# Final layer's closing PLE gate, residual add and last RMSNorm for token tile 1, reworked into column parts, with the output store split across queues

A Trainium2 kernel in raw Bass, reviewed for correctness before it was run.

## The reference

~~~python
import jax, jax.numpy as jnp
from jax import lax
import numpy as np
D_MODEL = 1024
BATCH = 1
SEQ = 256
DEPTH = 2
D_PLE = 256
HEAD_DIM = 64
FOX_WIDTH = D_MODEL // 2
FOX_HEADS = FOX_WIDTH // HEAD_DIM
HGRN_WIDTH = D_MODEL // 2
HGRN_HEADS = HGRN_WIDTH // HEAD_DIM
HGRN_KEY_DIM = HEAD_DIM
HGRN_VAL_DIM = HEAD_DIM
D_MIX = FOX_WIDTH + HGRN_WIDTH
IN_SPLIT_SIZES = (FOX_WIDTH, FOX_WIDTH, FOX_WIDTH, FOX_HEADS, HGRN_WIDTH, HGRN_WIDTH, HGRN_WIDTH, HGRN_WIDTH)
D_IN = sum(IN_SPLIT_SIZES)
IN_SPLIT_IDX = tuple(int(v) for v in np.cumsum(IN_SPLIT_SIZES)[:-1])
Q_BLOCK = 128
CHUNK = 64
D_FF = 2816
N_EXPERTS = 8
TOP_K = 2
D_EXPERT = 3584
N_DENSE = (DEPTH + 1) // 2
N_MOE = DEPTH // 2
EPS = 1e-6
kernel_name = "hybrid_fox_hgrn2_moe_ple_trunk"
def rmsnorm(x, gain):
    xf = x.astype(jnp.float32)
    y = xf * lax.rsqrt(jnp.mean(xf * xf, axis=-1, keepdims=True) + EPS)
    return (y * gain.astype(jnp.float32)).astype(x.dtype)
def head_rmsnorm(x, gain, n_heads):
    b, s, w = x.shape
    xh = x.reshape(b, s, n_heads, w // n_heads)
    return rmsnorm(xh, gain.reshape(n_heads, w // n_heads)).reshape(b, s, w)
def forgetting_attention(q, k, v, fgate_logit, fgate_bias):
    b, s, _ = q.shape
    h, dh = FOX_HEADS, HEAD_DIM
    q = q.reshape(b, s, h, dh)
    k = k.reshape(b, s, h, dh)
    v = v.reshape(b, s, h, dh)
    log_f = jax.nn.log_sigmoid(fgate_logit.astype(jnp.float32) + fgate_bias.astype(jnp.float32))
    c = jnp.cumsum(log_f, axis=1).transpose(0, 2, 1)
    nb = s // Q_BLOCK
    q_blocks = q.reshape(b, nb, Q_BLOCK, h, dh).transpose(1, 0, 3, 2, 4)
    c_blocks = c.reshape(b, h, nb, Q_BLOCK).transpose(2, 0, 1, 3)
    starts = jnp.arange(nb, dtype=jnp.int32) * Q_BLOCK
    k_pos = jnp.arange(s, dtype=jnp.int32)
    scale = dh ** -0.5
    def attend_block(args):
        q_blk, c_blk, start = args
        logits = jnp.einsum('bhqd,bkhd->bhqk', q_blk, k, preferred_element_type=jnp.float32) * scale
        logits = logits + c_blk[..., None] - c[:, :, None, :]
        q_pos = start + jnp.arange(Q_BLOCK, dtype=jnp.int32)
        causal = k_pos[None, :] <= q_pos[:, None]
        probs = jax.nn.softmax(jnp.where(causal, logits, -jnp.inf), axis=-1)
        return jnp.einsum('bhqk,bkhd->bqhd', probs.astype(v.dtype), v)
    out = lax.map(attend_block, (q_blocks, c_blocks, starts))
    return out.transpose(1, 0, 2, 3, 4).reshape(b, s, h * dh)
def hgrn2_recurrence(q, f_logit, i_in, lower_bound):
    b, s, _ = q.shape
    h, dk, dv = HGRN_HEADS, HGRN_KEY_DIM, HGRN_VAL_DIM
    f32 = jnp.float32
    lb = lower_bound.astype(f32).reshape(h, dk)
    log_f = jnp.logaddexp(jnp.log(lb), jnp.log1p(-lb) + jax.nn.log_sigmoid(f_logit.astype(f32).reshape(b, s, h, dk)))
    key = -jnp.expm1(log_f)
    nc = s // CHUNK
    def to_chunks(a, d):
        return a.reshape(b, nc, CHUNK, h, d).transpose(1, 0, 3, 2, 4)
    q_c = to_chunks(q.astype(f32), dk)
    k_c = to_chunks(key, dk)
    v_c = to_chunks(i_in.astype(f32), dv)
    b_c = jnp.cumsum(to_chunks(log_f, dk), axis=3)
    causal = jnp.tril(jnp.ones((CHUNK, CHUNK), dtype=bool))[:, :, None]
    def chunk_step(state, inp):
        q_t, k_t, v_t, b_t = inp
        decay = jnp.exp(jnp.where(causal, b_t[:, :, :, None, :] - b_t[:, :, None, :, :], -jnp.inf))
        scores = jnp.einsum('bhtd,bhsd,bhtsd->bhts', q_t, k_t, decay)
        out = jnp.einsum('bhts,bhsv->bhtv', scores, v_t) + jnp.einsum('bhtd,bhdv->bhtv', q_t * jnp.exp(b_t), state)
        b_end = b_t[:, :, -1:, :]
        new_state = jnp.exp(b_end[:, :, 0, :])[..., None] * state + jnp.einsum('bhsd,bhsv->bhdv', k_t * jnp.exp(b_end - b_t), v_t)
        return new_state, out
    state0 = jnp.zeros((b, h, dk, dv), f32)
    _, o = lax.scan(chunk_step, state0, (q_c, k_c, v_c, b_c))
    return o.transpose(1, 0, 3, 2, 4).reshape(b, s, h * dv).astype(q.dtype)
def swiglu(u, w_gate, w_up, w_down):
    return (jax.nn.silu(u @ w_gate) * (u @ w_up)) @ w_down
def moe_swiglu(u, w_router, w_gate, w_up, w_down):
    b, s, d = u.shape
    t = u.reshape(b * s, d)
    logits = jnp.dot(t, w_router, preferred_element_type=jnp.float32)
    top_logit, top_idx = lax.top_k(logits, TOP_K)
    top_w = jax.nn.softmax(top_logit, axis=-1)
    gate = jnp.einsum('tk,tke->te', top_w, jax.nn.one_hot(top_idx, N_EXPERTS, dtype=jnp.float32)).astype(u.dtype)
    out = jnp.zeros_like(t)
    for e in range(N_EXPERTS):
        out = out + gate[:, e:e + 1] * swiglu(t, w_gate[e], w_up[e], w_down[e])
    return out.reshape(b, s, d)
def setup_inputs(seed: int = 0) -> dict:
    key = jax.random.key(seed)
    ks = jax.random.split(key, 21)
    def nrm(k, shape, scale):
        return jax.random.normal(k, shape, jnp.float32) * scale
    def gain(k, shape):
        return 1.0 + nrm(k, shape, 0.02)
    return {
        'x': nrm(ks[0], (BATCH, SEQ, D_MODEL), 1.0),
        'p': nrm(ks[1], (DEPTH, BATCH, SEQ, D_PLE), 1.0),
        'w_in': nrm(ks[2], (DEPTH, D_MODEL, D_IN), D_MODEL ** -0.5),
        'fox_gate_bias': 2.0 + nrm(ks[3], (DEPTH, FOX_HEADS), 0.5),
        'fox_out_gain': gain(ks[4], (DEPTH, FOX_WIDTH)),
        'hgrn_lb_logits': nrm(ks[5], (DEPTH, HGRN_WIDTH), 0.1),
        'hgrn_out_gain': gain(ks[6], (DEPTH, HGRN_WIDTH)),
        'w_out': nrm(ks[7], (DEPTH, D_MIX, D_MODEL), D_MIX ** -0.5),
        'mix_norm_gain': gain(ks[8], (DEPTH, D_MODEL)),
        'ffn_norm_gain': gain(ks[9], (DEPTH, D_MODEL)),
        'ple_norm_gain': gain(ks[10], (DEPTH, D_MODEL)),
        'w_ffn_gate': nrm(ks[11], (N_DENSE, D_MODEL, D_FF), D_MODEL ** -0.5),
        'w_ffn_up': nrm(ks[12], (N_DENSE, D_MODEL, D_FF), D_MODEL ** -0.5),
        'w_ffn_down': nrm(ks[13], (N_DENSE, D_FF, D_MODEL), D_FF ** -0.5),
        'w_router': nrm(ks[14], (N_MOE, D_MODEL, N_EXPERTS), D_MODEL ** -0.5),
        'w_exp_gate': nrm(ks[15], (N_MOE, N_EXPERTS, D_MODEL, D_EXPERT), D_MODEL ** -0.5),
        'w_exp_up': nrm(ks[16], (N_MOE, N_EXPERTS, D_MODEL, D_EXPERT), D_MODEL ** -0.5),
        'w_exp_down': nrm(ks[17], (N_MOE, N_EXPERTS, D_EXPERT, D_MODEL), D_EXPERT ** -0.5),
        'w_ple': nrm(ks[18], (DEPTH, D_PLE, D_MODEL), D_PLE ** -0.5),
        'w_ple_gate': nrm(ks[19], (DEPTH, D_MODEL, D_MODEL), D_MODEL ** -0.5),
        'final_norm_gain': gain(ks[20], (D_MODEL,)),
    }
def reference(x, p, w_in, fox_gate_bias, fox_out_gain, hgrn_lb_logits, hgrn_out_gain, w_out, mix_norm_gain, ffn_norm_gain, ple_norm_gain, w_ffn_gate, w_ffn_up, w_ffn_down, w_router, w_exp_gate, w_exp_up, w_exp_down, w_ple, w_ple_gate, final_norm_gain):
    lb_cum = jnp.cumsum(jax.nn.softmax(hgrn_lb_logits.astype(jnp.float32), axis=0), axis=0)
    lower_bounds = lb_cum - lb_cum[0:1]
    h = x
    for i in range(DEPTH):
        u = rmsnorm(h, mix_norm_gain[i])
        z = u @ w_in[i]
        fq, fk, fv, fg, hq, hf, hi, hg = jnp.split(z, IN_SPLIT_IDX, axis=-1)
        a_out = head_rmsnorm(forgetting_attention(fq, fk, fv, fg, fox_gate_bias[i]), fox_out_gain[i], FOX_HEADS)
        r_out = head_rmsnorm(hgrn2_recurrence(hq, hf, hi, lower_bounds[i]), hgrn_out_gain[i], HGRN_HEADS) * jax.nn.silu(hg)
        h = h + jnp.concatenate([a_out, r_out], axis=-1) @ w_out[i]
        u = rmsnorm(h, ffn_norm_gain[i])
        j = i // 2
        if i % 2 == 0:
            h = h + swiglu(u, w_ffn_gate[j], w_ffn_up[j], w_ffn_down[j])
        else:
            h = h + moe_swiglu(u, w_router[j], w_exp_gate[j], w_exp_up[j], w_exp_down[j])
        u = rmsnorm(h, ple_norm_gain[i])
        h = h + (p[i] @ w_ple[i]) * jax.nn.sigmoid(u @ w_ple_gate[i])
    return rmsnorm(h, final_norm_gain)
_drawn_inputs = setup_inputs
def setup_inputs(seed=0):
    import zlib
    import numpy as np
    out = dict(_drawn_inputs(seed))
    spreads = {}
    factors = {'hgrn_out_gain': 4.846,
     'ple_norm_gain': 40.115,
     'final_norm_gain': 25.621,
     'ffn_norm_gain': 2.877,
     'fox_out_gain': 2.723}
    for name, (base, spread) in spreads.items():
        noise = np.random.default_rng([zlib.crc32(name.encode()), seed]).standard_normal(out[name].shape)
        drawn = base * np.exp(spread * noise) if base else spread * noise
        out[name] = __import__('jax').numpy.asarray(drawn.astype(out[name].dtype))
    for name, factor in factors.items():
        out[name] = (out[name] * factor).astype(out[name].dtype)
    return out
~~~

## The kernel before

This version passed the check below.

Parts that the change does not touch are left out, as marked.

~~~python
from contextlib import ExitStack
import concourse.bass as bass
from concourse import mybir
P = 128
DEPTH = 2
SEQ = 256
TT = SEQ // P
D = 1024
KT = D // P
DPLE = 256
PKT = DPLE // P
HD = 64
NH = 8
W = NH * HD
NP = NH // 2
DIN = 7 * W + NH
DFF = 2816
NE = 8
DEX = 3584
NC = 512
HALF = KT // 2
CHUNK = HALF * NC
RAW = 7
SPLIT = 6
LEAD = 4
FFR = (DFF + NC - 1) // NC
EXR = DEX // NC
OVER = (2 * SEQ) // (P + 1)
ITEMS = NE + OVER
EPS = 1e-6
NEG = -1.0e30
LEVELS = [1, 2, 4, 8, 16, 32, 64]
NL = len(LEVELS) + 1
STEPS = len(LEVELS) + 3
ALU = mybir.AluOpType
ACT = mybir.ActivationFunctionType
# ... lines 37 to 40 left out
AX = mybir.AxisListType.X
COL = dict(fq=0, fk=W, fv=2 * W, fg=3 * W, hq=3 * W + NH, hf=4 * W + NH, hi=5 * W + NH, hg=6 * W + NH)
IN_ORDER = ["hg", "hf", "hq", "fq", "fk", "hi", "fv"]
OUT_ORDER = [(1, 1), (0, 1), (0, 0), (1, 0)]
IN_TRANSPOSED = ["hf", "fq", "fk", "hq"]
ROW_NORM = lambda k: (k % 3) * DEPTH * KT + (k // 3) * KT
ROW_FOX = 3 * DEPTH * KT
ROW_HGRN = ROW_FOX + DEPTH * NP
ROW_LB = ROW_HGRN + DEPTH * NP
EXP_ORDER = [("g", 0, 0), ("g", 0, 1), ("u", 0, 0), ("u", 0, 1)]
# ... lines 51 to 54 left out
EXP_LOADS = len(EXP_ORDER)
# ... lines 56 to 76 left out
QUARTERS = [(0, 0), (0, 1), (1, 0), (1, 1)]
STATIC = static_chunks()
NSTATIC = len(STATIC)
TAIL = ple_chunks(1)
TURN_NORM = [0, 2, 3, 4, 6, 7]
TURN_MIX = [1, 5]
MOE_NORM = 4
# ... lines 84 to 91 left out
def trunk(nc, x, p, w_in, fox_gate_bias, fox_out_gain, hgrn_lb_logits, hgrn_out_gain, w_out,
# ... lines 93 to 95 left out
    with ctx:
        def sb(name, shape, dt=F32):
            return ctx.enter_context(nc.sbuf_tensor(name, shape, dt))
        def sem(name):
            return ctx.enter_context(nc.semaphore(name))
# ... lines 101 to 182 left out
        gainrow = region(8192, D)
        uTeh, uTel = uTh[:, :, 0:P], uTl[:, :, 0:P]
        exhT = [[hTr[:, i, r * NC:(r + 1) * NC].rearrange("p (c n) -> p c n", c=4) for i in range(2)] for r in range(2)]
        fgain = region(9216, D)
        fout = region(1024, TT, D)
        psum = [ctx.enter_context(nc.psum_tensor(f"bank{i}", [P, NC], F32)) for i in range(8)]
        def bank(b, *shape):
            if len(shape) == 2:
                return psum[b][:, 0:shape[0] * shape[1]].rearrange("p (a b) -> p a b", a=shape[0])
            return psum[b][:, :]
        at = [0]
        tok = nc.dram_tensor("tok", [SEQ, D], F32).ap()
        ybuf = nc.dram_tensor("ybuf", [2 * SEQ + P, D], F32).ap()
        def stat(n):
            v = small[:, at[0]:at[0] + n]
            at[0] += n
            return v
        ssq, ms, ry, rt = stat(TT), stat(TT), stat(TT), stat(TT)
        nmax = stat(2 * NH)
        rsum = stat(2 * NH)
        hm, hy, ht = stat(4 * NH), stat(4 * NH), stat(4 * NH)
        lba, lbb, lbc = stat(2 * NP), stat(2 * NP), stat(NP)
        logit, top, topf = stat(2 * NE), stat(2 * NE), stat(2 * NE)
        topi = small[:, at[0]:at[0] + 2 * NE].bitcast(U32)
        at[0] += 2 * NE
        oh1, oh2, selected = stat(2 * NE), stat(2 * NE), stat(2 * NE)
        gdiff, gexp, g1, g2 = stat(TT), stat(TT), stat(TT), stat(TT)
        table = stat(5 * NE).rearrange("p (a b) -> p a b", a=5)
        tprod = stat(5 * NE).rearrange("p (a b) -> p a b", a=5)
        items = stat(5 * (ITEMS + 1)).rearrange("p (a b) -> p a b", a=5)
        over, nover, hot = stat(NE), stat(NE), stat(NE)
        iitem = stat(4)
        row_of, spare, row_sb, unused, idle = stat(TT), stat(1), stat(1), stat(1), stat(1)
        get_row, put_row = (small[:, at[0] + k:at[0] + k + 1].bitcast(U32) for k in range(2))
        at[0] += 2
        assert at[0] <= 512
        filled = sems("filled", RAW)
# ... lines 220 to 241 left out
        NN = 3 * DEPTH + 1
# ... lines 243 to 263 left out
        cross_ready = sems("cross_ready", DEPTH)
        logits = sems("logits", DEPTH)
        nmax_ready = sems("nmax_ready", DEPTH)
        probs_ready = sems("probs_ready", DEPTH)
        pT_psum = sems("pT_psum", DEPTH)
        pT_ready = sems("pT_ready", DEPTH)
        hgrn_o = sems("hgrn_o", DEPTH)
        fox_o = sems("fox_o", DEPTH)
        hsq, hms, hln, hry = (sems(n, DEPTH) for n in ("hsq", "hms", "hln", "hry"))
        mix_ready = sems("mix_ready", DEPTH)
        ffsil, ffh_ready, ffT_ps, ffT_hi, ffT_ready = (sem(n) for n in ("ffsil", "ffh_ready", "ffT_ps", "ffT_hi", "ffT_ready"))
        pT_ps, pT_hi, pT_rd, ple_sig = (sems(n, DEPTH) for n in ("ppT_psum", "ppT_hi", "ppT_ready", "ple_sig"))
        rlog, rdiff, rexp, sel_count, ranks, table_ready = (sem(n) for n in ("rlog", "rdiff", "rexp", "sel_count", "ranks", "table_ready"))
        sel_ready, row_ps, get_ready, put_ready, xT_ps, euh_ready, eul_ready = (sem(n) for n in (
            "sel_ready", "row_ps", "get_ready", "put_ready", "xT_ps", "euh_ready", "eul_ready"))
        exsil, exh_ready, exT_ps, exT_hi, exT_ready = (sem(n) for n in ("exsil", "exh_ready", "exT_ps", "exT_hi", "exT_ready"))
        y_ready, hacc, mchain = (sem(n) for n in ("y_ready", "hacc", "mchain"))
        out_ready = sem("out_ready")
        first_slots = sem("first_slots")
        def rows_of(w2, k0, nk, c0, n):
            return w2[k0 * P:(k0 + nk) * P, c0:c0 + n].rearrange("(k p) n -> p k n", p=P)
        def source(key):
            kind, l, c, hf = key
            if kind == "in" and c in IN_TRANSPOSED:
                return rows_of(w_in[l], 0, KT, COL[c] + hf * NC // 2, NC // 2)
            if kind == "in":
                return rows_of(w_in[l], hf * HALF, HALF, COL[c], NC)
            if kind == "out":
                return rows_of(w_out[l], hf * HALF, HALF, c * NC, NC)
            if kind in ("fg", "fu"):
                w = (w_ffn_gate if kind == "fg" else w_ffn_up)[0]
                if ff_halves(c) == 1:
                    return rows_of(w, 0, KT, c * NC, NC // 2)
                return rows_of(w, hf * HALF, HALF, c * NC, NC)
            if kind == "fd":
                return rows_of(w_ffn_down[0], 4 * c + 2 * hf, 2, 0, D)
            if kind == "pe":
# ... lines 301 to 310 left out
        def _(sp):
            for t in range(TT):
                sp.dma_start(h[:, t, :], x[0, t * P:(t + 1) * P, :]).then_inc(x_in[t], 16)
            for n, key in enumerate(STATIC):
                src = source(key)
                if n == RAW:
                    sp.wait_ge(gates_zeroed, 2)
                    for c0 in (0, HD):
                        sp.dma_start(wfg[:, :, c0:c0 + NH], rows_of(w_in[0], 0, KT, COL["fg"], NH)).then_inc(wfg_in[0], 16)
                    with nc.allow_non_contiguous_dma(reason="a few gate biases, one per partition"):
                        for c0 in (0, HD):
                            sp.dma_start(bias[c0:c0 + NH, :], fox_gate_bias.rearrange("l h -> h l")).then_inc(small_in, 16)
                    sp.dma_start(wr[:, :, :], w_router[0].rearrange("(k p) e -> p k e", p=P)).then_inc(small_in, 16)
                if n >= RAW:
                    sp.wait_ge(consumed, n - RAW + 1)
                sp.dma_start(as_k(raw[:, n % RAW, :], src.shape[1]), src).then_inc(filled[n % RAW], 16)
            def expert(i, e):
                for n, (kind, r, hf) in enumerate(EXP_ORDER):
                    sp.wait_ge(consumed, i * EXP_LOADS + (NSTATIC + n - RAW + 1))
                    if kind == "d":
                        r0 = r * NC + hf * 2 * P
# ... lines 332 to 334 left out
                        src = w[0, bass.ds(e, 1), hf * HALF * P:(hf + 1) * HALF * P, r * NC:(r + 1) * NC]
                    s = (NSTATIC + n) % RAW
                    sp.dma_start(as_k(raw[:, s, :], 2 if kind == "d" else HALF),
                                 src.rearrange("a (k p) n -> p (a k) n", p=P)).then_inc(filled[s], 16)
            with sp.Fori(0, NE - 1) as i:
                expert(i, i)
            sp.wait_ge(table_ready, 1)
            n_items = sp.value_load(item_expert[0:1, ITEMS:ITEMS + 1], min_val=NE, max_val=ITEMS)
            with sp.Fori(NE - 1, n_items) as i:
                expert(i, sp.value_load(item_expert[0:1, bass.ds(i, 1)], min_val=0, max_val=NE - 1))
            for k, key in enumerate(TAIL):
                src = source(key)
                sp.wait_ge(consumed, n_items * EXP_LOADS + (NSTATIC - RAW + k + 1))
                sp.dma_start(as_k(raw[:, (NSTATIC + k) % RAW, :], src.shape[1]), src).then_inc(filled[(NSTATIC + k) % RAW], 16)
            sp.wait_ge(scattered, n_items * 16 + 16)
            for t in range(TT):
                rows2 = ybuf[t * 2 * P:(t + 1) * 2 * P, :]
                sp.dma_start(back[t], rows2.rearrange("(p k) n -> p k n", k=2)).then_inc(yb_in[t], 16)
            for t in range(TT):
                sp.wait_ge(out_ready, t + 1)
                sp.dma_start(out[0, t * P:(t + 1) * P, :], fout[:, t, :]).then_inc(stored, 16)
            sp.wait_ge(stored, 16 * TT)
        @block.gpsimd
        def _(pool):
            nc.gpsimd.memset(rows[:, :], 0.0).then_inc(rows_zeroed, 1)
            nc.gpsimd.memset(eps[:, :], EPS).then_inc(eps_ready, 1)
            nc.gpsimd.memset(ident[:, :], 0.0).then_inc(ident_zeroed, 1)
            pool.wait_ge(ident_zeroed, 1)
            nc.gpsimd.affine_select(out=ident[:, :], in_=ident[:, :], compare_op=ALU.not_equal, fill=1.0,
                                    base=0, pattern=[[-1, P]], channel_multiplier=1).then_inc(ident_ready, 1)
            nc.gpsimd.memset(wfg[:, :, :], 0.0).then_inc(gates_zeroed, 1)
            nc.gpsimd.memset(bias[:, :], 0.0).then_inc(gates_zeroed, 1)
            for t in (masks, before, pick):
                v = t[:, :, :] if len(t.shape) == 3 else t[:, :]
                nc.gpsimd.memset(v, 0.0).then_inc(zeroed, 1)
            nc.gpsimd.memset(causal[:, :], 0.0).then_inc(zeroed, 1)
            nc.gpsimd.memset(ones[:, :], 1.0).then_inc(zeroed, 1)
            nc.gpsimd.memset(scores[:, :, :, :], 0.0).then_inc(zeroed, 1)
            nc.gpsimd.iota(iota[:, :], pattern=[[1, P]], base=0, channel_multiplier=0,
                           allow_small_or_imprecise_dtypes=True).then_inc(consts, 1)
# ... lines 375 to 403 left out
            def fetch(i, turns):
                pool.wait_ge(pool_turn, turns)
                pool.wait_ge(get_ready, i + 1)
                nc.gpsimd.tensor_tensor(idle, spare, spare, ALU.add).then_inc(pool_turn, 1)
                nc.gpsimd.indirect_dma_start(xg, None, tok, bass.IndirectOffsetOnAxis(ap=get_row, axis=0)).then_inc(xg_in, 16)
            pool.wait_ge(un_ready, MOE_NORM * TT + 2)
            nc.gpsimd.dma_start(tok[P:2 * P, :], un[:, 1, :]).then_inc(scattered, 16)
            pool.wait_ge(tok_in, 16)
            pool.wait_ge(scattered, 16)
# ... lines 413 to 417 left out
            with pool.Fori(0, n_items) as i:
# ... lines 419 to 421 left out
                pool.wait_ge(y_ready, i * 2 + 4)
                nc.gpsimd.tensor_tensor(idle, spare, spare, ALU.add).then_inc(pool_turn, 1)
                nc.gpsimd.indirect_dma_start(ybuf, bass.IndirectOffsetOnAxis(ap=put_row, axis=0), ysb, None).then_inc(scattered, 16)
        @block.scalar
        def _(act):
            act.wait_ge(rows_zeroed, 1)
            for k, g in enumerate((mix_norm_gain, ffn_norm_gain, ple_norm_gain)):
                r0 = k * DEPTH * KT
                act.dma_start(rows[r0:r0 + DEPTH * KT, :], g.rearrange("l (k p) -> (l k) p", p=P)).then_inc(vec_in, 16)
            for r0, g in ((ROW_FOX, fox_out_gain), (ROW_HGRN, hgrn_out_gain), (ROW_LB, hgrn_lb_logits)):
                act.dma_start(rows[r0:r0 + DEPTH * NP, :], g.rearrange("l (k p) -> (l k) p", p=P)).then_inc(vec_in, 16)
            nc.scalar.preload_act_table(ACT.Sqrt)
            def load_wfg(l):
                src = rows_of(w_in[l], 0, KT, COL["fg"], NH)
                for c0 in (0, HD):
                    act.dma_start(wfg[:, :, c0:c0 + NH], src).then_inc(wfg_in[l], 16)
            def load_p(l):
                act.dma_start(pn[:, :, :], p[l, 0].rearrange("(t p) d -> p t d", p=P)).then_inc(p_in[l], 16)
            def norm(k, t):
                nc.scalar.activation(un[:, t, :], h[:, t, :], ACT.Square, accum_out=ssq[:, t:t + 1]).then_inc(sq_done, 1)
                act.wait_ge(sq_done, k * TT + t + 1)
                nc.scalar.activation(ry[:, t:t + 1], ssq[:, t:t + 1], ACT.Sqrt, bias=eps[:, :], scale=1.0 / D).then_inc(ry_ready, 1)
            ahead = [0]
            def hi_upto(m):
# ... lines 446 to 452 left out
            def hi_parts(turn, t):
                for q in range(2):
                    act.wait_ge(tmp_ready, 4 * turn + 2 * t + q + 1)
                    s = slice(t * P, (t + 1) * P)
                    nc.scalar.activation(uTh[:, 4 * q:4 * q + 4, s], uT[:, 4 * q:4 * q + 4, s], ACT.Copy).then_inc(uh_ready, 1)
            def unit_exp(l, u):
                act.wait_ge(nmax_ready[l], u + 1)
# ... lines 460 to 463 left out
                for i, hd in enumerate(heads):
                    c = t * NH + hd
                    nc.scalar.activation(probs[u % 2][:, i * n:(i + 1) * n], bank(SBANK[u])[:, i * n:(i + 1) * n], ACT.Exp,
                                         bias=nmax[:, c:c + 1], accum_out=rsum[:, c:c + 1]).then_inc(probs_ready[l], 1)
            def pT_out(l, u):
                act.wait_ge(pT_psum[l], u + 1)
                nc.scalar.activation(probsT[u], bank(SBANK[u], 4, P), ACT.Copy).then_inc(pT_ready[l], 1)
            def head_square(l, j, b, ready, count):
                act.wait_ge(ready, count)
                nc.scalar.activation(sq[:, j % 2, :], bank(b), ACT.Square, scale=HD ** -0.5).then_inc(hsq[l], 1)
            def head_root(l, j):
                c = slice(j * NH, (j + 1) * NH)
                act.wait_ge(hms[l], j + 1)
                nc.scalar.activation(hy[:, c], hm[:, c], ACT.Ln).then_inc(hln[l], 1)
                act.wait_ge(hln[l], j + 1)
                nc.scalar.activation(hy[:, c], hy[:, c], ACT.Exp, scale=-0.5).then_inc(hry[l], 1)
            def head_hi(l, j):
                half, t = 1 - j // 2, j % 2
                act.wait_ge(tmp_ready, 4 * TURN_MIX[l] + j + 1)
                s = (slice(None), slice(4 * half, 4 * half + 4), slice(t * P, (t + 1) * P))
                nc.scalar.activation(uTh[s], uT[s], ACT.Copy).then_inc(uh_ready, 1)
            def mixer(l):
                first = STATIC.index(("in", l, "hg", 0))
                def out_of(to, b, func, scale, ready, count):
                    act.wait_ge(ready, count)
                    nc.scalar.activation(to, b, func, scale=scale).then_inc(proj_a[l], 1)
                nc.scalar.preload_act_table(ACT.Silu)
                hi_upto(first + 3)
# ... lines 492 to 571 left out
            hi_upto(out0 + 5)
            act.wait_ge(h_ready[1], 2)
            norm(1, 0)
            hi_upto(out0 + 6)
            hi_parts(TURN_NORM[1], 0)
            hi_upto(out0 + 7)
            act.wait_ge(h_ready[1], 4)
            norm(1, 1)
            nc.scalar.preload_act_table(ACT.Silu)
# ... lines 581 to 610 left out
            p_hi(0)
            act.wait_ge(h_ready[2], 2)
            norm(2, 0)
            hi_upto(pe0 + 2)
            hi_parts(TURN_NORM[2], 0)
            act.wait_ge(h_ready[2], 4)
            norm(2, 1)
            nc.scalar.preload_act_table(ACT.Sigmoid)
# ... lines 619 to 623 left out
            nc.scalar.preload_act_table(ACT.Sqrt)
            act.wait_ge(h_ready[3], 2)
            norm(3, 0)
            nc.scalar.preload_act_table(ACT.Sigmoid)
# ... lines 628 to 631 left out
            nc.scalar.preload_act_table(ACT.Sqrt)
            act.wait_ge(h_ready[3], 4)
            norm(3, 1)
            hi_parts(TURN_NORM[3], 1)
            mixer(1)
            def hi(n, i):
                s = NSTATIC + n
                act.wait_ge(*exp_filled(n, i))
                act.wait_ge(consumed, i * EXP_LOADS + (s - SPLIT + 1))
                nc.scalar.activation(whi[:, s % SPLIT, :], raw[:, s % RAW, :], ACT.Copy).then_inc(hi_a, 1)
            def tokens_hi(i, q):
                act.wait_ge(xT_ps, i * 2 + (q + 1))
                nc.scalar.activation(uTeh[:, 4 * q:4 * q + 4, :], bank(TOKENS[q], 4, P), ACT.Copy).then_inc(euh_ready, 1)
            def y_out(i):
                act.wait_ge(consumed, i * EXP_LOADS + (NSTATIC + EXP_LOADS))
                act.wait_ge(scattered, i * 16 + 16)
                for q in range(2):
# ... lines 649 to 654 left out
            for t in range(TT):
                act.wait_ge(h_ready[4], 2 * t + 2)
                norm(MOE_NORM, t)
                act.wait_ge(un_ready, MOE_NORM * TT + t + 1)
                if t == 0:
                    act.dma_start(tok[0:P, :], un[:, 0, :]).then_inc(tok_in, 16)
                hi(2 + t, 0)
            nc.scalar.preload_act_table(ACT.Exp)
            p_hi(1)
            act.dma_start(fgain, final_norm_gain.rearrange("(a d) -> a d", a=1).to_broadcast([P, D])).then_inc(fgain_in, 16)
            act.wait_ge(rdiff, 1)
            nc.scalar.activation(gexp, gdiff, ACT.Exp).then_inc(rexp, 1)
# ... lines 667 to 673 left out
            with act.Fori(0, n_items) as i:
                for n, (kind, r, hf) in enumerate(EXP_ORDER):
                    if kind == "g" and hf == 0 and r >= 1:
                        turn_hi(i, r - 1)
                    if kind == "g" and hf == 1:
                        act.wait_ge(consumed, i * EXP_LOADS + (NSTATIC + n + 1))
                        nc.scalar.activation(exs[r % 2], bank(r % 2), ACT.Silu).then_inc(exsil, 1)
                    if n == LAST_UP:
                        act.wait_ge(consumed, i * EXP_LOADS + (NSTATIC + LAST_UP + 1))
                        tokens_hi(i + 1, 0)
                        tokens_hi(i + 1, 1)
                    if n == LAST_UP + 1:
                        turn_hi(i, EXR - 1)
                    hi(n + LEAD, i)
                y_out(i)
            nc.scalar.preload_act_table(ACT.Sqrt)
            for t in range(TT):
                act.wait_ge(hacc, 2 + t)
                norm(5, t)
            hi_parts(TURN_NORM[5], 0)
            hi(LEAD, n_items)
            hi_parts(TURN_NORM[5], 1)
            nc.scalar.preload_act_table(ACT.Sigmoid)
            gate(1, 0, 0, first_gate[1], 1)
            gate(1, 0, 1, first_gate[1], 2)
            nc.scalar.preload_act_table(ACT.Sqrt)
            act.wait_ge(h_ready[6], 2)
            norm(6, 0)
            nc.scalar.preload_act_table(ACT.Sigmoid)
            for n in range(2):
                gate(1, 1, n, consumed, n_items * EXP_LOADS + (NSTATIC + 3 + 2 * n))
            nc.scalar.preload_act_table(ACT.Sqrt)
            act.wait_ge(h_ready[6], 4)
            norm(6, 1)
        @block.vector
        def _(dve):
            V = nc.vector
            chain = [0]
            def link(ins):
                chain[0] += 1
                ins.then_inc(dchain, 1)
                dve.wait_ge(dchain, chain[0])
            def refine(v, y, t):
                link(V.tensor_tensor(t, y, y, ALU.mult))
                link(V.tensor_tensor(t, t, v, ALU.mult))
                link(V.tensor_scalar(t, t, -0.5, 1.5, ALU.mult, ALU.add))
                link(V.tensor_tensor(y, y, t, ALU.mult))
            split_to = [0]
            def lo_part(n):
                return V.tensor_tensor(wlo[:, n % RAW, :], raw[:, n % RAW, :], whi[:, n % SPLIT, :].bitcast(F32),
                                       ALU.subtract).then_inc(lo_ready, 1)
            def lo_upto(m):
                while split_to[0] <= min(m, NSTATIC - 1):
                    dve.wait_ge(hi_a, split_to[0] + 1)
                    lo_part(split_to[0])
                    split_to[0] += 1
            def norm_root(k, t):
                c = slice(t, t + 1)
                dve.wait_ge(sq_done, k * TT + t + 1)
                V.tensor_scalar(ms[:, c], ssq[:, c], 1.0 / D, EPS, ALU.mult, ALU.add).then_inc(dchain, 1)
                chain[0] += 1
                dve.wait_ge(ry_ready, k * TT + t + 1)
                link(V.reciprocal(ry[:, c], ry[:, c]))
                link(V.scalar_tensor_tensor(rt[:, c], ry[:, c], ry[:, c], ms[:, c], ALU.mult, ALU.mult))
# ... lines 738 to 741 left out
            def normed(t):
                V.tensor_scalar(un[:, t, :], h[:, t, :], ry[:, t:t + 1], rt[:, t:t + 1], ALU.mult, ALU.mult).then_inc(un_ready, 1)
            def norm_gained(t):
                norm_root(MOE_NORM, t)
                link(V.tensor_tensor(ry[:, t:t + 1], ry[:, t:t + 1], rt[:, t:t + 1], ALU.mult))
                dve.wait_ge(gainrow_in, 16)
                V.scalar_tensor_tensor(un[:, t, :], h[:, t, :], ry[:, t:t + 1], gainrow, ALU.mult, ALU.mult).then_inc(un_ready, 1)
            def ungained_turn(t):
                for q in range(2):
# ... lines 751 to 761 left out
            def gains_rest(turn, t):
                for q in range(2):
                    s = (slice(None), slice(4 * q, 4 * q + 4), slice(t * P, (t + 1) * P))
                    dve.wait_ge(uh_ready, split_before(turn) + 2 * t + q + 1)
                    V.tensor_tensor(uTl[s], uT[s], uTh[s].bitcast(F32), ALU.subtract).then_inc(uT_ready, 1)
            def norm_rows(k):
                return [ROW_NORM(k), ROW_NORM(k) + 4]
# ... lines 769 to 774 left out
            def rows_to_put(i):
                link_row(V.tensor_scalar(unused, row_sb, 0.0, None, ALU.is_equal), 5 * i + 3)
                link_row(V.tensor_tensor(unused, unused, spare, ALU.mult), 5 * i + 4)
                dve.wait_ge(scattered, i * 16 + 16)
                V.scalar_tensor_tensor(put_row, row_sb, -2.0, unused, ALU.add, ALU.add).then_inc(put_ready, 1)
            def link_row(ins, n):
                ins.then_inc(mchain, 1)
# ... lines 782 to 785 left out
            def choose(t):
# ... lines 787 to 791 left out
                link(V.tensor_copy(topf[:, c], topi[:, c]))
                V.tensor_scalar(oh1[:, c], iota[:, 0:NE], topf[:, t * NE:t * NE + 1], None, ALU.is_equal).then_inc(dchain, 1)
                chain[0] += 1
                link(V.tensor_scalar(oh2[:, c], iota[:, 0:NE], topf[:, t * NE + 1:t * NE + 2], None, ALU.is_equal))
            def add_to_h(t, n, of, ready):
                hv_ = h[:, t, n * NC:(n + 1) * NC]
                V.tensor_tensor(hv_, of, hv_, ALU.add).then_inc(ready, 1)
            def halves(v, m):
                f = v.rearrange("p a b -> p (a b)").rearrange("p (b u m) -> p b u m", u=2, m=m)
# ... lines 801 to 808 left out
            def mixer(l):
# ... lines 810 to 812 left out
                if l == 1:
                    for m in range(NP):
                        V.tensor_scalar(fT[:, m, :], fT[:, m, :], oml[:, l, m:m + 1], lb[:, l, m:m + 1], ALU.mult, ALU.add).then_inc(dchain, 1)
                        chain[0] += 1
                    for m in range(NP):
# ... lines 818 to 837 left out
                def unit_max(u):
# ... lines 839 to 844 left out
                    c0 = t * NH + heads[0]
                    V.tensor_reduce(nmax[:, c0:c0 + 2 * len(heads) - 1:2], s3, AX, ALU.max, negate=True).then_inc(nmax_ready[l], 1)
                def decay(i):
                    m = LEVELS[i]
# ... lines 849 to 1059 left out
            def lo(n, i):
                dve.wait_ge(hi_a, i * EXP_LOADS + (NSTATIC + n + 1))
                lo_part(NSTATIC + n)
            mixer(1)
# ... lines 1064 to 1082 left out
            V.tensor_tensor(gdiff, top2[:, :, 1], top2[:, :, 0], ALU.subtract).then_inc(rdiff, 1)
            V.tensor_tensor(selected, oh1, oh2, ALU.add).then_inc(sel_count, 1)
            dve.wait_ge(rows_known, TT + 1)
            for t in range(TT):
# ... lines 1087 to 1108 left out
            link(V.tensor_scalar(items[:, 0:2, NE:ITEMS], items[:, 0:2, NE:ITEMS], -float(P), None, ALU.add))
            V.tensor_scalar(items[:, 4, ITEMS:ITEMS + 1], nover[:, NE - 1:NE], float(NE), None, ALU.add).then_inc(hacc, 1)
            dve.wait_ge(hacc, 1)
            V.tensor_copy(item_expert[:, :], items[:, 4, :]).then_inc(table_ready, 1)
# ... lines 1113 to 1122 left out
            def add_experts(t):
                dve.wait_ge(yb_in[t], 16)
                link(V.scalar_tensor_tensor(h[:, t, :], back[t][:, 0, :], g1[:, t:t + 1], h[:, t, :], ALU.mult, ALU.add))
                V.scalar_tensor_tensor(h[:, t, :], back[t][:, 1, :], g2[:, t:t + 1], h[:, t, :], ALU.mult, ALU.add).then_inc(hacc, 1)
            dve.wait_ge(rexp, 1)
            link(V.tensor_scalar(g1, gexp, 1.0, None, ALU.add))
# ... lines 1129 to 1132 left out
            with dve.Fori(0, n_items) as i:
# ... lines 1134 to 1136 left out
                for n, (kind, r, hf) in enumerate(EXP_ORDER):
# ... lines 1138 to 1144 left out
                        rows_to_get(i + 1)
                    if kind == "u" and hf == 1:
                        dve.wait_ge(exsil, i * EXR + (r + 1))
                        dve.wait_ge(consumed, i * EXP_LOADS + (NSTATIC + n + 1))
                        V.tensor_tensor(exh[r % 2], bank(2 + r % 2), exs[r % 2], ALU.mult).then_inc(exh_ready, 1)
                    if n == LAST_UP:
                        tokens_lo(i + 1, 0)
                        tokens_lo(i + 1, 1)
                    if n == LAST_UP + 1:
                        turn_lo(EXR - 1)
                    lo(n + LEAD, i)
            add_experts(0)
            norm(5, 0)
            add_experts(1)
            gains(TURN_NORM[5], 0, norm_rows(5))
            norm(5, 1)
            lo(LEAD, n_items)
            gains(TURN_NORM[5], 1, norm_rows(5))
            for t in range(TT):
                for n in range(2):
                    add_ple(1, t, n)
                norm_root(6, t)
                link(V.tensor_tensor(ry[:, t:t + 1], ry[:, t:t + 1], rt[:, t:t + 1], ALU.mult))
                dve.wait_ge(fgain_in, 16)
                V.scalar_tensor_tensor(fout[:, t, :], h[:, t, :], ry[:, t:t + 1], fgain, ALU.mult, ALU.mult).then_inc(out_ready, 1)
        @block.tensor
        def _(pe):
            T = nc.tensor
            def norm(k, t):
                pe.wait_ge(un_ready, k * TT + t + 1)
                transposes(t)
            def transposes(t):
                for q in range(2):
                    for c in range(4):
                        last = T.transpose(bank(4 + 2 * t + q, 4, P)[:, c, :], un[:, t, (4 * q + c) * P:(4 * q + c + 1) * P], ident[:, :])
                    last.then_inc(uT_psum, 1)
            def product(o, sth, stl, mvh, mvl, start, stop):
                T.matmul(o, sth, mvh, start=start, stop=False)
                T.matmul(o, sth, mvl, start=False, stop=False)
                return T.matmul(o, stl, mvh, start=False, stop=stop)
            def parts(n, k):
                return as_k(whi[:, n % SPLIT, :], k), as_k(wlo[:, n % RAW, :], k)
            def arrived(key):
# ... lines 1188 to 1201 left out
            def mixer(l):
# ... lines 1203 to 1224 left out
                def quarter(name, b, t, hf):
# ... lines 1226 to 1228 left out
                    elif hf == 1:
                        last.then_inc(tile0_in[l], 1)
                def forget(c0, n):
                    pe.wait_ge(wfg_in[l], 32)
                    for k in range(KT):
# ... lines 1234 to 1295 left out
                def attend(t):
                    pe.wait_ge(proj_a[l], 13 + t)
                    pe.wait_ge(pT_ready[l], 4 if t == 0 else 6)
                    nk = t + 1
                    for u in ((0, 1) if t == 0 else (2, 3, 4, 5)):
# ... lines 1301 to 1360 left out
                for t in range(TT):
# ... lines 1362 to 1369 left out
                    if l == 1:
                        if t == 0:
                            pe.wait_ge(h_ready[3], 3)
                        forget(t * P, P)
                        if t == 0:
# ... lines 1375 to 1437 left out
                s = slice(t * P, (t + 1) * P)
                for n in range(2):
                    c = slice(n * NC, (n + 1) * NC)
                    for k in range(PKT):
                        last = product(bank(2 * t + n), pT[0][:, k, s], pT[1][:, k, s], wh[:, k, c], wl[:, k, c],
                                       start=k == 0, stop=k == PKT - 1)
                if t == TT - 1:
                    last.then_inc(consumed, 1)
            def gated(l, chunk_in, turn_next):
                ready = split_before(TURN_NORM[3 * l + 2])
                pe.wait_ge(uT_ready, ready + 2)
                for n, hf in QUARTERS:
                    last = one_tile(bank(4 + n), chunk_in(1 + 2 * n + hf), 0, hf, HALF)
                    if hf == 1:
                        last.then_inc(first_gate[l], 1)
                    if (n, hf) == (0, 0):
                        norm(3 * l + 2, 1)
                pe.wait_ge(uT_ready, ready + 4)
                for n, hf in QUARTERS:
                    one_tile(bank(6 + n), chunk_in(1 + 2 * n + hf), 1, hf, HALF).then_inc(consumed, 1)
                    if (n, hf) == (1, 0):
                        turn_next()
            pe.wait_ge(ident_ready, 1)
            pe.wait_ge(vec_in, 16 * 6)
            T.transpose(bank(0)[:, 0:P], rows[:, :], ident[:, :]).then_inc(vec_T, 1)
            for t in range(TT):
                norm(0, t)
            mixer(0)
            def gate_up(kind, r, hf):
                b0 = 0 if kind == "fg" else 2
                both_tiles([bank(b0 + t) for t in range(TT)], arrived((kind, 0, r, hf)), hf, HALF)
            def turn_hidden(r):
                for t in range(TT):
                    pe.wait_ge(ffh_ready, 2 * r + t + 1)
                    for c in range(2 * ff_halves(r)):
                        last = T.transpose(bank(2 + t, 4, P)[:, c, :], ffh[t][:, c * P:(c + 1) * P], ident[:, :])
                    last.then_inc(ffT_ps, 1)
# ... lines 1475 to 1506 left out
            L = FFR - 1
# ... lines 1508 to 1574 left out
            with pe.Fori(0, n_items) as i:
                def chunk_in(n, k):
                    pe.wait_ge(lo_ready, i * EXP_LOADS + (NSTATIC + n + 1))
                    return parts(NSTATIC + n, k)
                def turn(r):
# ... lines 1580 to 1585 left out
                for n, (kind, r, hf) in enumerate(EXP_ORDER):
# ... lines 1587 to 1607 left out
                    if kind == "g" and hf == 0 and r >= 1:
                        turn(r - 1)
                    if n == SELECT_AT + 1:
                        rows_of_item(i + 1)
                    if n == LAST_UP:
                        turn_tokens(i + 1)
                    if n == LAST_UP + 1:
                        turn(EXR - 1)
            def tail_in(k):
                pe.wait_ge(lo_ready, n_items * EXP_LOADS + (NSTATIC + k + 1))
                return parts(NSTATIC + k, PKT if k == 0 else HALF)
            pe.wait_ge(euh_ready, n_items * 2 + 2)
            pe.wait_ge(eul_ready, n_items * 2 + 2)
            for t in range(TT):
                embed(1, tail_in(0), t)
            pe.wait_ge(y_ready, n_items * 2 + 2)
            norm(5, 0)
            gated(1, tail_in, lambda: None)
UNITS = [(0, 0, [0, 2, 4, 6]), (0, 1, [1, 3, 5, 7]),
         (1, 0, [0, 2]), (1, 1, [1, 3]), (1, 0, [4, 6]), (1, 1, [5, 7])]
SBANK = [4, 5, 6, 7, 4, 5]
FOX_BANK = [6, 7]
HGRN_BANK = [3, 0]
P_BANK = [0, 2]
RANKS = 5
PUT_AT = 6
LAST_UP = EXP_ORDER.index(("u", EXR - 1, 1))
SELECT_AT = LAST_UP - 12
TOKENS = [7, 3]
ZEROED = 6
CONSTS = 6 + 2 * len(LEVELS)
_INS = ['x', 'p', 'w_in', 'fox_gate_bias', 'fox_out_gain', 'hgrn_lb_logits', 'hgrn_out_gain', 'w_out',
        'mix_norm_gain', 'ffn_norm_gain', 'ple_norm_gain', 'w_ffn_gate', 'w_ffn_up', 'w_ffn_down', 'w_router',
        'w_exp_gate', 'w_exp_up', 'w_exp_down', 'w_ple', 'w_ple_gate', 'final_norm_gain']
_OUTS = [((1, SEQ, D), 'float32')]
def kernel(**inputs):
    import numpy as _np
    import concourse.bacc as _bacc
    from concourse import mybir as _mybir
    from concourse.bass_utils import run_bass_kernel_spmd as _run
    nc = _bacc.Bacc("TRN2", target_bir_lowering=False, num_devices=1, dynamic_dma_scratch_size=2048)
    arrays, args = {}, []
    for name in _INS:
        a = _np.ascontiguousarray(inputs[name])
        arrays[f"in_{name}_dram"] = a
        args.append(nc.dram_tensor(f"in_{name}_dram", a.shape, _mybir.dt.from_np(a.dtype), kind="ExternalInput").ap())
    for i, (shape, dtype) in enumerate(_OUTS):
        dt = _mybir.dt.from_np(_np.dtype(dtype))
        args.append(nc.dram_tensor(f"out_{i}_dram", shape, dt, kind="ExternalOutput").ap())
# ... lines 1657 to 1661 left out
~~~

## The change

The change shortens the serial tail after the last matmul. For token tile 1 of layer 1, the second 512 columns of the PLE gate are computed as two 256-column parts, so the sigmoid, residual add and squared sum of the first part run while TensorE works on the second. The mean square is gathered from three partial sums, and `h * fgain` is formed early so that only the per-row scale remains once the root is known. The final tile is stored as two halves, one from the SP queue and one from the ACT queue.

~~~diff
--- before.py
+++ after.py
@@ -197,8 +197,9 @@
             v = small[:, at[0]:at[0] + n]
             at[0] += n
             return v
         ssq, ms, ry, rt = stat(TT), stat(TT), stat(TT), stat(TT)
+        ssq_part, ms_part = stat(TT), stat(1)
         nmax = stat(2 * NH)
         rsum = stat(2 * NH)
         hm, hy, ht = stat(4 * NH), stat(4 * NH), stat(4 * NH)
         lba, lbb, lbc = stat(2 * NP), stat(2 * NP), stat(NP)
@@ -278,8 +279,9 @@
             "sel_ready", "row_ps", "get_ready", "put_ready", "xT_ps", "euh_ready", "eul_ready"))
         exsil, exh_ready, exT_ps, exT_hi, exT_ready = (sem(n) for n in ("exsil", "exh_ready", "exT_ps", "exT_hi", "exT_ready"))
         y_ready, hacc, mchain = (sem(n) for n in ("y_ready", "hacc", "mchain"))
         out_ready = sem("out_ready")
+        part_sq, part_ms, last_gate = sem("part_sq"), sem("part_ms"), sem("last_gate")
         first_slots = sem("first_slots")
         def rows_of(w2, k0, nk, c0, n):
             return w2[k0 * P:(k0 + nk) * P, c0:c0 + n].rearrange("(k p) n -> p k n", p=P)
         def source(key):
@@ -349,12 +351,13 @@
             sp.wait_ge(scattered, n_items * 16 + 16)
             for t in range(TT):
                 rows2 = ybuf[t * 2 * P:(t + 1) * 2 * P, :]
                 sp.dma_start(back[t], rows2.rearrange("(p k) n -> p k n", k=2)).then_inc(yb_in[t], 16)
-            for t in range(TT):
-                sp.wait_ge(out_ready, t + 1)
-                sp.dma_start(out[0, t * P:(t + 1) * P, :], fout[:, t, :]).then_inc(stored, 16)
-            sp.wait_ge(stored, 16 * TT)
+            sp.wait_ge(out_ready, 1)
+            sp.dma_start(out[0, 0:P, :], fout[:, 0, :]).then_inc(stored, 16)
+            sp.wait_ge(out_ready, 2)
+            sp.dma_start(out[0, P:2 * P, 0:NC], fout[:, 1, 0:NC]).then_inc(stored, 16)
+            sp.wait_ge(stored, 16 * (TT + 1))
         @block.gpsimd
         def _(pool):
             nc.gpsimd.memset(rows[:, :], 0.0).then_inc(rows_zeroed, 1)
             nc.gpsimd.memset(eps[:, :], EPS).then_inc(eps_ready, 1)
@@ -699,13 +702,26 @@
             nc.scalar.preload_act_table(ACT.Sqrt)
             act.wait_ge(h_ready[6], 2)
             norm(6, 0)
             nc.scalar.preload_act_table(ACT.Sigmoid)
-            for n in range(2):
-                gate(1, 1, n, consumed, n_items * EXP_LOADS + (NSTATIC + 3 + 2 * n))
+            gate(1, 1, 0, consumed, n_items * EXP_LOADS + (NSTATIC + 3))
+            act.wait_ge(h_ready[6], 3)
+            nc.scalar.activation(un[:, 1, 0:NC], h[:, 1, 0:NC], ACT.Square, accum_out=ssq_part[:, 0:1]).then_inc(part_sq, 1)
+            for j, (c0, n) in enumerate(LAST_PARTS):
+                act.wait_ge(last_gate, j + 1)
+                nc.scalar.activation(sig[:, 1, c0:c0 + n], bank(7)[:, c0 - NC:c0 - NC + n], ACT.Sigmoid).then_inc(ple_sig[1], 1)
+                if j == 0:
+                    act.wait_ge(h_ready[6], 4)
+                    nc.scalar.activation(un[:, 1, c0:c0 + n], h[:, 1, c0:c0 + n], ACT.Square, accum_out=ssq_part[:, 1:2]).then_inc(part_sq, 1)
             nc.scalar.preload_act_table(ACT.Sqrt)
-            act.wait_ge(h_ready[6], 4)
-            norm(6, 1)
+            act.wait_ge(h_ready[6], 5)
+            c0, n = LAST_PARTS[-1]
+            nc.scalar.activation(un[:, 1, c0:c0 + n], h[:, 1, c0:c0 + n], ACT.Square, accum_out=ssq[:, 1:2]).then_inc(sq_done, 1)
+            act.wait_ge(sq_done, 6 * TT + 2)
+            act.wait_ge(part_ms, 1)
+            nc.scalar.activation(ry[:, 1:2], ssq[:, 1:2], ACT.Sqrt, bias=ms_part, scale=1.0 / D).then_inc(ry_ready, 1)
+            act.wait_ge(out_ready, 3)
+            act.dma_start(out[0, P:2 * P, NC:D], fout[:, 1, NC:D]).then_inc(stored, 16)
         @block.vector
         def _(dve):
             V = nc.vector
             chain = [0]
@@ -1159,15 +1175,41 @@
             gains(TURN_NORM[5], 0, norm_rows(5))
             norm(5, 1)
             lo(LEAD, n_items)
             gains(TURN_NORM[5], 1, norm_rows(5))
-            for t in range(TT):
-                for n in range(2):
-                    add_ple(1, t, n)
-                norm_root(6, t)
-                link(V.tensor_tensor(ry[:, t:t + 1], ry[:, t:t + 1], rt[:, t:t + 1], ALU.mult))
-                dve.wait_ge(fgain_in, 16)
-                V.scalar_tensor_tensor(fout[:, t, :], h[:, t, :], ry[:, t:t + 1], fgain, ALU.mult, ALU.mult).then_inc(out_ready, 1)
+            for n in range(2):
+                add_ple(1, 0, n)
+            norm_root(6, 0)
+            link(V.tensor_tensor(ry[:, 0:1], ry[:, 0:1], rt[:, 0:1], ALU.mult))
+            dve.wait_ge(fgain_in, 16)
+            V.scalar_tensor_tensor(fout[:, 0, :], h[:, 0, :], ry[:, 0:1], fgain, ALU.mult, ALU.mult).then_inc(out_ready, 1)
+            def gained_out(c0, n):
+                V.tensor_tensor(fout[:, 1, c0:c0 + n], h[:, 1, c0:c0 + n], fgain[:, c0:c0 + n], ALU.mult).then_inc(dchain, 1)
+                chain[0] += 1
+            add_ple(1, 1, 0)
+            dve.wait_ge(h_ready[6], 3)
+            gained_out(0, NC)
+            for j, (c0, n) in enumerate(LAST_PARTS):
+                dve.wait_ge(ple_sig[1], 4 + j)
+                s = slice(c0, c0 + n)
+                link(V.tensor_tensor(prod[:, 1, s], bank(3)[:, c0 - NC:c0 - NC + n], sig[:, 1, s], ALU.mult))
+                V.tensor_tensor(h[:, 1, s], h[:, 1, s], prod[:, 1, s], ALU.add).then_inc(h_ready[6], 1)
+                if j == 0:
+                    dve.wait_ge(part_sq, 2)
+                    link(V.tensor_tensor(ms_part, ssq_part[:, 0:1], ssq_part[:, 1:2], ALU.add))
+                    V.tensor_scalar(ms_part, ms_part, 1.0 / D, EPS, ALU.mult, ALU.add).then_inc(part_ms, 1)
+                dve.wait_ge(h_ready[6], 4 + j)
+                gained_out(c0, n)
+            dve.wait_ge(part_ms, 1)
+            dve.wait_ge(sq_done, 6 * TT + 2)
+            link(V.tensor_scalar(ms[:, 1:2], ssq[:, 1:2], 1.0 / D, ms_part, ALU.mult, ALU.add))
+            dve.wait_ge(ry_ready, 6 * TT + 2)
+            link(V.reciprocal(ry[:, 1:2], ry[:, 1:2]))
+            link(V.scalar_tensor_tensor(rt[:, 1:2], ry[:, 1:2], ry[:, 1:2], ms[:, 1:2], ALU.mult, ALU.mult))
+            link(V.tensor_scalar(rt[:, 1:2], rt[:, 1:2], -0.5, 1.5, ALU.mult, ALU.add))
+            for c0 in (0, NC):
+                v = fout[:, 1, c0:c0 + NC]
+                V.tensor_scalar(v, v, ry[:, 1:2], rt[:, 1:2], ALU.mult, ALU.mult).then_inc(out_ready, 1)
         @block.tensor
         def _(pe):
             T = nc.tensor
             def norm(k, t):
@@ -1452,9 +1494,9 @@
                         last.then_inc(first_gate[l], 1)
                     if (n, hf) == (0, 0):
                         norm(3 * l + 2, 1)
                 pe.wait_ge(uT_ready, ready + 4)
-                for n, hf in QUARTERS:
+                for n, hf in QUARTERS[:2] if l == 1 else QUARTERS:
                     one_tile(bank(6 + n), chunk_in(1 + 2 * n + hf), 1, hf, HALF).then_inc(consumed, 1)
                     if (n, hf) == (1, 0):
                         turn_next()
             pe.wait_ge(ident_ready, 1)
@@ -1622,8 +1664,17 @@
                 embed(1, tail_in(0), t)
             pe.wait_ge(y_ready, n_items * 2 + 2)
             norm(5, 0)
             gated(1, tail_in, lambda: None)
+            for c0, n in LAST_PARTS:
+                for hf in range(2):
+                    wh, wl = tail_in(3 + hf)
+                    for k in range(HALF):
+                        kk = hf * HALF + k
+                        c = slice(c0 - NC, c0 - NC + n)
+                        last = product(bank(7)[:, c], uTh[:, kk, P:2 * P], uTl[:, kk, P:2 * P], wh[:, k, c], wl[:, k, c],
+                                       start=kk == 0, stop=kk == KT - 1)
+                last.then_inc(last_gate, 1)
 UNITS = [(0, 0, [0, 2, 4, 6]), (0, 1, [1, 3, 5, 7]),
          (1, 0, [0, 2]), (1, 1, [1, 3]), (1, 0, [4, 6]), (1, 1, [5, 7])]
 SBANK = [4, 5, 6, 7, 4, 5]
 FOX_BANK = [6, 7]
@@ -1633,8 +1684,9 @@
 PUT_AT = 6
 LAST_UP = EXP_ORDER.index(("u", EXR - 1, 1))
 SELECT_AT = LAST_UP - 12
 TOKENS = [7, 3]
+LAST_PARTS = [(NC, NC // 2), (NC + NC // 2, NC // 2)]
 ZEROED = 6
 CONSTS = 6 + 2 * len(LEVELS)
 _INS = ['x', 'p', 'w_in', 'fox_gate_bias', 'fox_out_gain', 'hgrn_lb_logits', 'hgrn_out_gain', 'w_out',
         'mix_norm_gain', 'ffn_norm_gain', 'ple_norm_gain', 'w_ffn_gate', 'w_ffn_up', 'w_ffn_down', 'w_router',
~~~

## The check

The check is the build for the chip, then a run in the instruction-level simulator with its race detector on. The run must end, and the outputs must be finite and agree with the reference within bounds. The ways it can end:

A. it passes
B. a data race: two accesses to the same memory (SBUF, PSUM or DRAM) that nothing orders, a PSUM bank conflict among them
C. a semaphore race: a wait that different increments can meet, or an increment or clear that is not ordered with a wait and can change what the wait sees
D. deadlock or hang: instructions wait on each other for ever, whether the build finds the cycle, the simulator stops, or the run times out
E. NaN or inf turns up in an output or on the way
F. wrong values: finite, but they differ from the reference by more than the check allows
G. a read of memory that was never written or still holds another tile's data, or an access out of bounds
H. the build refuses the kernel: no space, an operand or instruction that the hardware rules do not allow, or a check of the builder such as low-precision accumulation
I. the chip stops the program with an error

## The review, before the run

**Bank 7, shared by TensorE and ScalarE (least trusted).** The new PE loop runs over `LAST_PARTS = [(512, 256), (768, 256)]`. Both parts go to the same bank, `product(bank(7)[:, c], ...)`, as columns 0–255 and then 256–511.

After part 0, `last.then_inc(last_gate, 1)` releases ACT. ACT then runs `activation(sig[:, 1, c0:c0 + n], bank(7)[:, c0 - NC:c0 - NC + n], ACT.Sigmoid)` on columns 0–255. PE has no wait between the parts: `tail_in(3)` and `tail_in(4)` wait only on `lo_ready`, which is already met. So PE goes straight into the 24 matmuls of part 1 (8 k × 3 products, all 128 partitions) in bank 7 while ACT reads that bank.

- The columns are disjoint, but the Trainium skill's PSUM page puts the hazard at bank × 32-partition quadrant. A TensorE write against a ScalarE read of other columns in that bank still collides.
- Part 1's first matmul has `start=True`, which clears the written-bits of the whole bank. Part 0's data survives because its group is closed, so the accumulation values are right.
- The overlap is real in time. It is the purpose of the split, and 24 matmuls of 256 columns outlast the start of one sigmoid.
- No semaphore from ACT back to PE orders the pair. The old code gave each half its own bank, `bank(6 + n)`, and signalled after the whole bank was done.

**Entry to bank 7.** The earlier occupants are the norm 5 tile 1 transposes. `pe.wait_ge(uT_ready, ready + 4)` covers their evacuation. Safe.

**Bank 3.** DVE reads it in halves. PE finished it in `embed` before the gate, and `ple_sig` carries that order. Safe.

**consumed.** In the tail, embed adds 1 and the two quarters of `QUARTERS[:2]` add 2, giving NSTATIC+3. That is the count awaited by `gate(1, 1, 0, ...)`. The SP tail loads need at most NSTATIC−2 and `hi(LEAD, n_items)` needs NSTATIC−1. Nobody misses the two removed increments. `turn_next` was an empty lambda for layer 1.

**Other counts.**
- ple_sig[1] gets 3 from the gates, then 4 and 5. DVE waits 4 + j.
- h_ready[6] reaches 2, 3, 4, 5. ACT waits 2, 3, 4, 5.
- part_sq reaches 2, and the second increment needs only h_ready 4, which DVE issues before its wait. No cycle.
- sq_done and ry_ready both end at 14 = 6·TT+2.
- out_ready reaches 3. SP waits 1 and 2, ACT waits 3.
- `stored` gets three DMAs of 16, and the only wait is the full 48, so two queues feeding it is harmless.

**SBUF hazards.**
- ACT overwrites `un[:, 1, 0:NC]` only after h_ready 3, which follows PE's transposes of `un` through consumed.
- DVE writes `h` columns that ACT is not squaring at that moment.
- `gained_out` does not wait at once, but the next `link` waits for the whole `dchain` count, so the in-place scale of `fout` sees complete data.
- `fout[:, 1, :]` is now written earlier than before, inside an overlaid region. Its layout is not shown. Aliasing with `sig` or `prod` is a small remaining doubt.

**Space and shapes.** `small` grows from 452 to 455 columns, under 512. `wh[:, k, c]` stays inside 512 columns and `kk` covers 0–7. Three more semaphores are requested; the total is not visible.

**Numerics.** `ms_part` is (p0+p1)/D + EPS. It is used as the Sqrt bias and as the added scalar of `ms`, so EPS enters once. `rt` = 1.5 − 0.5·ry²·ms matches the earlier Newton step, and reordering the gain multiply costs only rounding. `ssq_part` is written by both squares before it is read.

Everything closes except bank 7. The remaining question is whether the detector judges PSUM by bank or by bytes.

A 17%, B 74%, C 2%, D 1%, E 1%, F 2%, G 1%, H 1%, I 1%

Forecast: B

## The result

The version failed with a data race.

~~~text
PsumBankConflict: PSUM bank conflict (core 0): Activation READ(bank7) and the earlier PE WRITE(bank7) both use PSUM bank 7, partitions 0-31, and nothing orders them: the earlier instruction is PE instruction #7399 and engine Activation is only synchronized with PE instructions through #7380. Two engines may not access one 2048-byte PSUM bank within the same 32-partition quadrant at the same time, reads included and whether or not their bytes overlap (here partitions 0-127 on PE and 0-127 on Activation): the bank is one single-ported RAM per partition and the hardware does not arbitrate. On trn2 the NEFF runs to completion and NRT reports TRAINIUM_NC_ERROR_TYPE_PSUM_COLLISION (NRT_EXEC_COMPLETED_WITH_ERR, code 1004), a colliding read can return corrupted data and a colliding Activation or DVE write is mostly dropped; measured for every pairing of a PE write, an Activation read or write and a DVE read or write in one block, clean across quadrants and across banks. Order the two with a semaphore wait, or put them on different banks. (neuron-cc's scheduler fences such pairs, in a pass concourse does not run; Tile serializes the accesses to each PSUM bank.)
Prior Instruction I-7469 :  PE Matmult out=[dt.float32@bank7_set+256:[[512, 128], [1, 256]]] in=[dt.float32r@whi_set+1280:[[12288, 128], [1, 256]], dt.float32r@uTh_set+1664:[[2048, 128], [1, 128]]] start_tensor_calc=False stop_tensor_calc=False tile_size=(128, 128) tile_position=(0, 0) 
Current Instruction I-1943 : ACT Activation wait:S[last_gate]>=1 out=[dt.float32@work_set+5632:[[12288, 128], [1, 256]]] in=[dt.float32@bank7_set:[[512, 128], [1, 256]], 0, 1, 0] func=ActivationFunctionType.Sigmoid  update:S[ple_sig1]++1
~~~

## The repair

A later version passed the same check. Against the failing version:

~~~diff
--- before.py
+++ after.py
@@ -702,19 +702,19 @@
             nc.scalar.preload_act_table(ACT.Sqrt)
             act.wait_ge(h_ready[6], 2)
             norm(6, 0)
             nc.scalar.preload_act_table(ACT.Sigmoid)
             gate(1, 1, 0, consumed, n_items * EXP_LOADS + (NSTATIC + 3))
             act.wait_ge(h_ready[6], 3)
             nc.scalar.activation(un[:, 1, 0:NC], h[:, 1, 0:NC], ACT.Square, accum_out=ssq_part[:, 0:1]).then_inc(part_sq, 1)
             for j, (c0, n) in enumerate(LAST_PARTS):
                 act.wait_ge(last_gate, j + 1)
-                nc.scalar.activation(sig[:, 1, c0:c0 + n], bank(7)[:, c0 - NC:c0 - NC + n], ACT.Sigmoid).then_inc(ple_sig[1], 1)
+                nc.scalar.activation(sig[:, 1, c0:c0 + n], bank(LAST_GATE[j])[:, 0:n], ACT.Sigmoid).then_inc(ple_sig[1], 1)
                 if j == 0:
                     act.wait_ge(h_ready[6], 4)
                     nc.scalar.activation(un[:, 1, c0:c0 + n], h[:, 1, c0:c0 + n], ACT.Square, accum_out=ssq_part[:, 1:2]).then_inc(part_sq, 1)
             nc.scalar.preload_act_table(ACT.Sqrt)
             act.wait_ge(h_ready[6], 5)
             c0, n = LAST_PARTS[-1]
             nc.scalar.activation(un[:, 1, c0:c0 + n], h[:, 1, c0:c0 + n], ACT.Square, accum_out=ssq[:, 1:2]).then_inc(sq_done, 1)
             act.wait_ge(sq_done, 6 * TT + 2)
             act.wait_ge(part_ms, 1)
@@ -1659,38 +1659,40 @@
                 pe.wait_ge(lo_ready, n_items * EXP_LOADS + (NSTATIC + k + 1))
                 return parts(NSTATIC + k, PKT if k == 0 else HALF)
             pe.wait_ge(euh_ready, n_items * 2 + 2)
             pe.wait_ge(eul_ready, n_items * 2 + 2)
             for t in range(TT):
                 embed(1, tail_in(0), t)
             pe.wait_ge(y_ready, n_items * 2 + 2)
             norm(5, 0)
             gated(1, tail_in, lambda: None)
-            for c0, n in LAST_PARTS:
+            pe.wait_ge(ple_sig[1], 1)
+            for j, (c0, n) in enumerate(LAST_PARTS):
                 for hf in range(2):
                     wh, wl = tail_in(3 + hf)
                     for k in range(HALF):
                         kk = hf * HALF + k
                         c = slice(c0 - NC, c0 - NC + n)
-                        last = product(bank(7)[:, c], uTh[:, kk, P:2 * P], uTl[:, kk, P:2 * P], wh[:, k, c], wl[:, k, c],
+                        last = product(bank(LAST_GATE[j])[:, 0:n], uTh[:, kk, P:2 * P], uTl[:, kk, P:2 * P], wh[:, k, c], wl[:, k, c],
                                        start=kk == 0, stop=kk == KT - 1)
                 last.then_inc(last_gate, 1)
 UNITS = [(0, 0, [0, 2, 4, 6]), (0, 1, [1, 3, 5, 7]),
          (1, 0, [0, 2]), (1, 1, [1, 3]), (1, 0, [4, 6]), (1, 1, [5, 7])]
 SBANK = [4, 5, 6, 7, 4, 5]
 FOX_BANK = [6, 7]
 HGRN_BANK = [3, 0]
 P_BANK = [0, 2]
 RANKS = 5
 PUT_AT = 6
 LAST_UP = EXP_ORDER.index(("u", EXR - 1, 1))
 SELECT_AT = LAST_UP - 12
 TOKENS = [7, 3]
+LAST_GATE = [7, 4]
 LAST_PARTS = [(NC, NC // 2), (NC + NC // 2, NC // 2)]
 ZEROED = 6
 CONSTS = 6 + 2 * len(LEVELS)
 _INS = ['x', 'p', 'w_in', 'fox_gate_bias', 'fox_out_gain', 'hgrn_lb_logits', 'hgrn_out_gain', 'w_out',
         'mix_norm_gain', 'ffn_norm_gain', 'ple_norm_gain', 'w_ffn_gate', 'w_ffn_up', 'w_ffn_down', 'w_router',
         'w_exp_gate', 'w_exp_up', 'w_exp_down', 'w_ple', 'w_ple_gate', 'final_norm_gain']
 _OUTS = [((1, SEQ, D), 'float32')]
 def kernel(**inputs):
     import numpy as _np
~~~

## Which parts matter

Each of these was run through the same check:

- only the part of the repair at lines 1668 to 1668 (from `for c0, n in LAST_PARTS:`) of the failing version: failed with a data race, as before
- only the part of the repair at lines 1688 to 1688 (from `LAST_PARTS = [(NC, NC // 2), (NC + NC // 2, NC // 2)]`) of the failing version: failed with a data race, as before
- the repair without its part at lines 711 to 711 (from `nc.scalar.activation(sig[:, 1, c0:c0 + n], bank(7)[:, c0 - NC:c0 - NC `) of the failing version: gave wrong values ("output 0 (1, 256, 1024): relative error 2.231e-02 (under 2e-2 is asked for); farthest at (0, 229, 1011): -22.98365592956543 for -33.27973175048828")
- the repair without its part at lines 1674 to 1674 (from `last = product(bank(7)[:, c], uTh[:, kk, P:2 * P], uTl[:, kk, P:2 * P]`) of the failing version: failed with a data race, as before

## Why

**The fault.** In the failing version the last half of the layer-1 gate for token tile 1 is built in two parts, `LAST_PARTS = [(NC, NC // 2), (NC + NC // 2, NC // 2)]`. Both parts are written to one bank by `product(bank(7)[:, c], ...)`, first columns 0–255 and then columns 256–511.

After part 0, PE runs `last.then_inc(last_gate, 1)`. ACT meets `act.wait_ge(last_gate, j + 1)` with j = 0 and reads `bank(7)[:, c0 - NC:c0 - NC + n]`, which is columns 0–255. PE waits for nothing from ACT between the parts. Its only waits there are those in `tail_in`, on `lo_ready`.

**The message, counted out.**
- The PE instruction writes `bank7_set+256`, so it belongs to part 1.
- Its operand `uTh_set+1664` is 6·256 + 128, so kk = 6 in token tile 1.
- Its operand `whi_set+1280` is 2·512 + 256, so k = 2 at column 256. With hf = 1 and HALF = 4, kk is again 6.
- Each kk issues three matmuls and this is the first of its three, so it is number 6·3 + 1 = 19 of part 1's 24.
- The message says ACT is ordered with PE only through #7380, and 7380 + 19 = 7399, the number it reports. So #7380 fits the last matmul of part 0, the one that carries `last_gate`.
- The ACT instruction waits on `last_gate` >= 1 and reads bank 7 from column 0. It is the first part's sigmoid.

The bytes are disjoint. The bank and the partitions are the same, and that is what the checker compares.

**What removes it.** The repair sets `LAST_GATE = [7, 4]`. Part 1 is written to `bank(LAST_GATE[j])[:, 0:n]`, which is bank 4, while ACT reads part 0 from bank 7. The two engines then use different banks and the intended overlap is kept. This cures the fault; it does not merely silence the check.

The runs of parts sort the lines:
- Without the change at line 1674, the PE output, the race came back. Moving the write is what removes the race.
- Without the change at line 711, the ACT read, the race was gone but the values were wrong, with the farthest element at (0, 229, 1011). Row 229 lies in tile 1 and column 1011 in part 1. ACT was still reading `bank(7)` columns 256–511, which no gate matmul wrote any more. By the code, the last write there was `transposes(1)` from `norm(3 * l + 2, 1)`. The read has to follow the write, but it does not remove the race.
- Line 1688 alone only defines the new table, and the race stayed.
- Line 1668 alone, with `pe.wait_ge(ple_sig[1], 1)` and the `enumerate`, left the race as it was.

**The added wait.** Bank 4 held the gate of tile 0's first half, written through `bank(4 + n)` and evacuated by `gate(1, 0, 0, first_gate[1], 1)`. That gate comes after `hi_parts(TURN_NORM[5], 1)` in ACT order, so PE's earlier `uT_ready` wait does not cover it. The wait on `ple_sig[1]` orders PE's new write to bank 4 after that read. This rests on the first `ple_sig[1]` increment coming from that gate, whose body is left out. The repair without the wait was not run.

**Not settled.** Keeping bank 7 and making PE wait for `ple_sig[1]` to reach 4 before part 1 should also order the pair, at the cost of the overlap between part 0's sigmoid and part 1's matmuls. That was not run.

The three partial square sums, the split store and the reordered gain multiply have nothing to do with the fault. The repair leaves them unchanged, and that version passed.

## On a chip

Yes, if the two overlap in time. The Trainium skill's page "PSUM — Partial Sum Buffer" reports that a TensorE write against a ScalarE read in one bank and quadrant raises the collision error even at disjoint columns; the run ends with status 1004 and the read mostly returns wrong data, here the sigmoid input of part 0. No run of this kernel on a chip is shown.

## The review in hindsight

The review was right and named the exact pair. The deciding step was to ask what PE waits for between the two parts, answered with "`tail_in(3)` and `tail_in(4)` wait only on `lo_ready`". It then applied the rule by bank and quadrant instead of by column.

It also separated two questions that are easily merged. The `start=True` of part 1 clears written-bits but leaves part 0's data, so the accumulation is sound; the simultaneous access is the fault.

One weakness is real. The review ended with "whether the detector judges PSUM by bank or by bytes" and left 17% on a pass. The page it had just relied on says a different address in the same bank and quadrant still collides, so on the chip's rule little doubt remained. Its account of the waits (`consumed`, `ple_sig`, `h_ready`, `out_ready`, `stored`) fits the repaired version, which passed with these counts unchanged.

## What to carry to other kernels

When a matmul output is split into column parts so that another engine can start early, give each part its own PSUM bank, or make TensorE wait for the read. Disjoint columns of one bank are not separate. When a part moves to another bank, move the reader with it, and find which engine last read or wrote that bank and which wait orders TensorE after that access. In the run that left the reader on the old bank, no race was reported and the values were finite but wrong.
